# A change to a kernel

A Trainium2 kernel in Tile. Each change is traced through the code before it is run; then its result is given, and at the end why.

## The inputs

From the reference program:

~~~python
D_MODEL = 1024
BATCH = 1
SEQ = 1024
DEPTH = 1
N_META = 16
HGRN_HEAD_V = 128
HGRN_WIDTH = D_MODEL // 2
HGRN_HEADS = HGRN_WIDTH // HGRN_HEAD_V
HGRN_EXPAND = 128
HGRN_KDIM = HGRN_HEADS * HGRN_EXPAND
CHUNK = 64
POOL_WINDOWS = (2, 4, 8, 16)
POOL_GROUPS = len(POOL_WINDOWS)
POOL_WIDTH = D_MODEL // 2
POOL_GROUP_DIM = POOL_WIDTH // POOL_GROUPS
D_FF = 2816
CONV_WIDTH = 3
EPS = 1e-6
LOG_FLOOR = 1e-30
SPLITS = (HGRN_KDIM, HGRN_KDIM, HGRN_WIDTH, HGRN_WIDTH, POOL_WIDTH, D_MODEL, D_MODEL)
IN_COLS = sum(SPLITS)
kernel_name = "hybrid_hgrn2_pool_convffn_trunk"
_drawn_inputs = setup_inputs
def setup_inputs(seed: int = 0) -> dict:
    key = jax.random.key(seed)
    ks = jax.random.split(key, 24)
    nrm = lambda k, shape, s: jax.random.normal(k, shape, jnp.float32) * s
    gain = lambda k, shape: 1.0 + nrm(k, shape, 0.05)
    return {
        "x": nrm(ks[0], (BATCH, SEQ, D_MODEL), 1.0),
        "meta_tokens": nrm(ks[1], (N_META, D_MODEL), 1.0),
        "mix_norm_pre": gain(ks[2], (DEPTH, D_MODEL)),
        "mix_norm_post": gain(ks[3], (DEPTH, D_MODEL)),
        "w_in": nrm(ks[4], (DEPTH, D_MODEL, IN_COLS), D_MODEL ** -0.5),
        "hgrn_lower_bounds": nrm(ks[5], (DEPTH, HGRN_KDIM), 0.5),
        "hgrn_out_norm": gain(ks[6], (DEPTH, HGRN_WIDTH)),
        "w_branch_hgrn": nrm(ks[7], (DEPTH, HGRN_WIDTH, D_MODEL), HGRN_WIDTH ** -0.5),
        "pool_proj": nrm(ks[8], (DEPTH, POOL_GROUPS, POOL_GROUP_DIM, POOL_GROUP_DIM), POOL_GROUP_DIM ** -0.5),
        "pool_scale": gain(ks[9], (DEPTH, POOL_WIDTH)),
        "w_branch_pool": nrm(ks[10], (DEPTH, POOL_WIDTH, D_MODEL), POOL_WIDTH ** -0.5),
        "w_out": nrm(ks[11], (DEPTH, D_MODEL, D_MODEL), D_MODEL ** -0.5),
        "ffn_norm_pre": gain(ks[12], (DEPTH, D_MODEL)),
        "ffn_norm_post": gain(ks[13], (DEPTH, D_MODEL)),
        "ffn_w_gate": nrm(ks[14], (DEPTH, D_MODEL, D_FF), D_MODEL ** -0.5),
        "ffn_w_up": nrm(ks[15], (DEPTH, D_MODEL, D_FF), D_MODEL ** -0.5),
        "ffn_conv_w": nrm(ks[16], (DEPTH, CONV_WIDTH, D_FF), CONV_WIDTH ** -0.5),
        "ffn_conv_b": nrm(ks[17], (DEPTH, D_FF), 0.02),
        "ffn_w_down": nrm(ks[18], (DEPTH, D_FF, D_MODEL), D_FF ** -0.5),
    }
def setup_inputs(seed=0):
    import zlib
    import numpy as np
    out = dict(_drawn_inputs(seed))
    spreads = {}
    factors = {'ffn_conv_b': 4.908}
    for name, (base, spread) in spreads.items():
        noise = np.random.default_rng([zlib.crc32(name.encode()), seed]).standard_normal(out[name].shape)
        drawn = base * np.exp(spread * noise) if base else spread * noise
        out[name] = __import__('jax').numpy.asarray(drawn.astype(out[name].dtype))
    for name, factor in factors.items():
        out[name] = (out[name] * factor).astype(out[name].dtype)
    return out
~~~

## The kernel

This version passes the check below. Parts that the changes do not touch are left out, as marked.

~~~python
from contextlib import ExitStack, nullcontext
import concourse.bass as bass
import concourse.tile as tile
from concourse import mybir
from concourse.masks import make_identity
from concourse._compat import with_exitstack
F32 = mybir.dt.float32
F32R = mybir.dt.float32r
U8 = mybir.dt.uint8
AF = mybir.ActivationFunctionType
ALU = mybir.AluOpType
P = 128
D = 1024
SEQ = 1024
NM = 16
L = SEQ + NM
KD = D // P
HALO = 2
T0 = NM - HALO
TQ = L - T0
CW = TQ // 3
TILES = ((0, 1), (2, 3, 4), (5, 6, 7))
KS = (range(8), range(7, -1, -1), range(8))
LAST = 2
LATE_ON_POOL = tuple(HALO + i * P for i in (4, 5, 6))
SEAM = (("W", "W", "W", "W", "W", "W", "0.take", "1.take 0.add W 0.square m.join 0.norm 1.add 1.square 1.norm"),
        ("", "0.feat | W 1.load", "W 1.feat m.joined m.take", "W m.add m.square", "W m.norm", "W", "m.feat 2.take 2.add", "2.square 3.take 2.norm 3.add", "W 3.square 4.take 3.norm 4.add 4.square 4.norm"),
        ("2.load", "W 2.feat", "W", "3.feat W quarters", "4.feat W 4.sums 4.t2 4.neg", "W 4.t1 4.b22",
         "5.take 4.d3 5.add 4.t3", "5.square 6.take 5.norm 6.add 4.t4", ""))
SEAM4 = ("6.square 5.feat 7.take 6.norm 7.add", "7.square 5.sums 7.norm", "6.feat 5.t2 5.neg 6.sums", "", "7.feat 6.t2 6.neg 7.sums", "7.t2 5.t1 6.t1", "", "7.neg 7.t1 5.b22", "6.b22 5.d3 6.d3 7.b22", "5.t3 7.d3 6.t3 7.t3 5.t4 6.t4 7.t4")
HEADS = 4
NCH = 8
FF = 2816
KF = FF // P
POOL_WINDOWS = (2, 4, 8, 16)
EPS = 1e-6
LOG_FLOOR = 1e-30
KT = 6
HT = 514
HN = HT - HALO
HP = 528
HO = 16 - HALO
EARLY = 4
BEGUN_GATES = 6
SUMS_AT = {5: (2,), 6: (2, 1), 8: (3,), 9: (1,), 11: (4,), 13: (3,), 14: (1,), 15: (4,), 16: (0,), 17: (0,)}
FM_SLOTS = 26
LP = 1088
U0 = LP - L
NRAW = 3
ZA = 4
# ... lines 51 to 57 stand in the diff
CH_Q = [(0, CW), (CW, CW), (2 * CW, CW)]
class Traced:
    def __init__(self, engine):
        self.engine, self.last = engine, None
    def __getattr__(self, name):
        method = getattr(self.engine, name)
        if not callable(method) or name == "dma_start":
            return method
        def issue(*a, **k):
            self.last = method(*a, **k)
            return self.last
        return issue
@with_exitstack
def trunk_kernel(ctx: ExitStack, tc: tile.TileContext, x, meta_tokens, mix_norm_pre,
                 mix_norm_post, w_in, hgrn_lower_bounds, hgrn_out_norm, w_branch_hgrn,
                 pool_proj, pool_scale, w_branch_pool, w_out, ffn_norm_pre, ffn_norm_post,
                 ffn_w_gate, ffn_w_up, ffn_conv_w, ffn_conv_b, ffn_w_down, out):
    nc = tc.nc
    act, dve, pool_e, pe = Traced(nc.scalar), Traced(nc.vector), nc.gpsimd, nc.tensor
    cnt = [0]
    const = ctx.enter_context(tc.tile_pool(name="const", bufs=1))
    upool = ctx.enter_context(tc.tile_pool(name="upool", bufs=2))
    wst = ctx.enter_context(tc.tile_pool(name="wst", bufs=3))
    PSUM = bass.MemoryType.PSUM
    stage = {}
    def open_pool(key, bufs, space=bass.MemoryType.SB):
        stage[key] = ExitStack()
        cnt[0] += 1
        stage[key, "p"] = stage[key].enter_context(
            tc.tile_pool(name=f"{key}{cnt[0]}", bufs=bufs, space=space, reuse_waits="tile"))
    def close_pool(*keys):
        for key in keys:
            stage[key].close()
    dram = ctx.enter_context(tc.tile_pool(name="dram", bufs=1, space=bass.MemoryType.DRAM))
    def nm(s):
        cnt[0] += 1
        return f"{s}_{cnt[0]}"
    def slot(n, dtype=F32, name="s"):
        return stage["fm", "p"].tile([P, n], dtype, tag="fm", name=nm(name), padded_shape=[P, LP])
    def ubig(dtype, name, n=KD * LP):
        return upool.tile([P, n], dtype, tag="u", name=nm(name), padded_shape=[P, KD * LP])
    def bank(name="ps"):
        return stage["ps", "p"].tile([P, 512], F32, tag="ps", name=nm(name))
    def pair(name):
        return stage["pf", "p"].tile([P, 1024], F32, tag="pf", name=nm(name))
    def pair_banks(name="pt"):
        t = pair(name)
        return t[:, :512], t[:, 512:]
    def wraw_tile():
        return wst.tile([P, 1024], F32, tag="wraw", name=nm("wraw"), bufs=NRAW)
    def small(shape, name, tag, bufs=4):
        return sm.tile(shape, F32, tag=tag, name=nm(name), bufs=bufs)
    def rr(a):
        return a.bitcast(F32)
    open_pool("fm", FM_SLOTS)
    stage["sm"] = ExitStack()
    sm = stage["sm"].enter_context(tc.tile_pool(name="sm", bufs=4))
    open_pool("ps", 8, PSUM)
    grow = slot(P, name="grow")
    nc.scalar.dma_start(grow[:KD], mix_norm_pre.rearrange("o (k p) -> (o k) p", p=P) if len(mix_norm_pre.shape) == 2
                        else mix_norm_pre.rearrange("(k p) -> k p", p=P))
    eps_t = const.tile([P, 1], F32, name="eps_t")
    dve.memset(eps_t, EPS)
    act.activation(small([P, 1], "std", "ns"), eps_t, AF.Sqrt)
    ident = const.tile([P, P], F32, name="ident")
# ... lines 123 to 140 left out
        raw = wst.tile([P, n_k * n_c], F32, tag="wraw", name=nm("wraw"), bufs=NRAW, padded_shape=[P, 1024])
# ... lines 142 to 158 left out
    class Loader:
        def __init__(self, srcs, get=wsplit, first=None):
            self.srcs, self.get, self.got, self.at = srcs, get, [], 0
            self.ahead(first)
        def ahead(self, n=None):
            while len(self.got) < min(len(self.srcs), self.at + (n or AHEAD)):
                self.got += self.get(*self.srcs[len(self.got)])
        def next(self):
            self.at += 1
            return self.got[self.at - 1]
# ... lines 169 to 179 left out
    def proj_parts(w, col, n_k, xs, chunks, ws=None, name="pj", by_bank=0, cuts=(), ks=None):
# ... lines 181 to 184 left out
        for at, k in enumerate(ks or range(n_k - by_bank)):
# ... lines 186 to 198 left out
    class Strassen:
# ... lines 200 to 212 left out
        def ahead(self, n):
            while len(self.got) < min(len(self.seq), self.at + n):
                i = len(self.got)
                if i % 2 == 0 and i // 2 < len(self.kept):
                    parts_, tags = self.kept[i // 2]
                    both = [wst.tile([P, 1024], F32R, tag=t, name=nm(t), bufs=NRAW if t == "wraw" else 3) for t in tags]
                    for t, src in zip(both, parts_):
                        self.loaded = nc.sync.dma_start(rr(t), src)
                    for j in range(2):
                        self.got.append([t[:, j * 512 : j * 512 + 512].rearrange("p (k c) -> p k c", k=4) for t in both])
# ... lines 223 to 231 left out
                self.got.append((hi, lo))
# ... lines 233 to 238 left out
        def load_unit(self, u):
# ... lines 240 to 243 left out
            for h in range(2):
# ... lines 245 to 247 left out
                ab.append(v)
# ... lines 249 to 258 left out
        def operand(self, u, p):
            if (u, "first") in self.raws and p in ("P1", "P2"):
                return self.raws[u, "first"][p == "P2"]
            if p in ("P1", "P2", "P4"):
                return self.raws[u, "raw"][("P1", "P2", "P4").index(p)]
            return self.sums[u][("P5", "P6", "P7", "P3").index(p)]
# ... lines 265 to 308 left out
        def rest(self, u, between=None, load=None):
            def then(p):
                for f in (between or {}).get(p, ()):
# ... lines 312 to 330 left out
        def finish(self, at=0):
# ... lines 332 to 339 left out
    class Gates:
# ... lines 341 to 344 left out
        def __init__(self, units, run, early, quarters, base, halo, put):
# ... lines 346 to 354 left out
            self.when, self.ends = {"P6": [], "P5": []}, []
# ... lines 356 to 366 left out
        def load_unit(self, u):
# ... lines 368 to 371 left out
            for h in range(2):
# ... lines 373 to 375 left out
                ab.append(v)
            self.raws[u, "raw"] = ab[0][:, :, :P], ab[0][:, :, P:], ab[1][:, :, :P], ab[1][:, :, P:]
        def operand(self, u, p, hi, lo):
            if (u, "first") in self.raws and p in ("P1", "P2"):
                src = self.raws[u, "first"][p == "P2"]
            else:
# ... lines 382 to 391 left out
                src = {"P1": a11, "P2": a12, "P4": a22, "P7": a21}.get(p)
# ... lines 393 to 396 left out
        def ahead(self, n):
            while len(self.got) < min(len(self.seq), self.step + n):
# ... lines 399 to 405 left out
                self.got.append((hi, lo))
        def product(self, u, p, onto=None):
            assert self.seq[self.step] == (u, p)
            x = pair(p) if onto is None else onto
            self.step += 1
            whi, wlo = self.got[self.step - 1]
            q = self.MOVING[p]
            c0, o0, n = self.span(u, p) if p != "P7" else (0, self.inner(u), HN)
            cuts = [(c0, o0, 512 - o0), (c0 + 512 - o0, 512, n - 512 + o0)][: 1 + (n + o0 > 512)]
            go = dict(skip_group_check=onto is not None)
            for k in range(4):
                xh, xl = (self.bq[q + h][k * len(self.bq[q + h]) // 4] for h in "hl")
                kk = k % xh.shape[1]
                xh, xl = xh[:, kk, :], xl[:, kk, :]
                for c, o, w in cuts:
                    d = x[:, o : o + w]
                    pe.matmul(d, whi[:, k, :], xh[:, c : c + w], start=(k == 0 and onto is None), stop=False, **go)
                    pe.matmul(d, whi[:, k, :], xl[:, c : c + w], start=False, stop=False, **go)
                for c, o, w in cuts:
                    pe.matmul(x[:, o : o + w], wlo[:, k, :], xh[:, c : c + w], start=False, stop=(k == 3), **go)
            return x
        def span(self, u, p="P1"):
            if p in self.SECOND:
                return 0, 0, HN
            n = self.halo(u)
            return self.base - n, (512 - HN // 2 - n if n else 0), n + HN
        def inner(self, u):
            return 512 - HN // 2 if self.halo(u) else 0
        def at(self, u, x, p="P1"):
            if p == "P7":
                return x[:, self.inner(u) : self.inner(u) + HN]
            _, o, n = self.span(u, p)
            return x[:, o : o + n]
        def out(self, u, i, h):
            n = HN if h else HN + self.halo(u)
            if self.units_kind(u) == "V":
                if (u, i) not in self.outs:
                    self.outs[u, i] = slot(NM + L, name="vz")
                t0 = NM + (HF if h else 0)
                return self.outs[u, i][:, t0 : t0 + n]
            if (u, "h", h) not in self.outs:
                self.outs[u, "h", h] = slot(2 * HP, name="go")
            return self.outs[u, "h", h][:, i * HP : i * HP + n]
        def share(self, e, i, n, name):
            if (e, name) not in self.shared:
                self.shared[e, name] = slot(2 * HP, name=name)
            return self.shared[e, name][:, i * HP : i * HP + n]
        def begin(self, e):
            xs = []
            n = [self.span(e + i)[2] for i in range(2)]
            for i in range(2):
                xs.append(self.product(e + i, "P1"))
                self.p1s[e + i] = self.share(e // 2, i, n[i], "p1")
                act.copy(self.p1s[e + i], self.at(e + i, xs[i]))
                self.ahead(self.lead)
                yield
            for i in range(2):
                u = e + i
                self.product(u, "P2", xs[i])
                self.outs[u, "c11"] = self.share(e // 2, i, n[i], "c11")
                self.put(u, 0, 0, self.at(u, xs[i]), None, self.outs[u, "c11"])
                self.ahead(self.lead)
                yield
        def rest(self, u, load=None):
            begun = u < self.early
            x = None
            def end(p=None):
                if u == self.run[-1] and p == "P6":
                    load_ahl()
                self.then()
                self.ahead(self.lead)
                if self.when.get(p):
                    self.when[p].pop(0)()
                self.background()
            if not begun:
                c11 = self.out(u, 0, 0)
                x = self.product(u, "P1")
                act.copy(c11, self.at(u, x))
                end()
                y = self.product(u, "P2")
                self.put(u, 0, 0, c11, self.at(u, y), c11)
                end()
            x = self.product(u, "P6", x)
            c12, c22 = self.out(u, 0, 1), self.out(u, 1, 1)
            n = self.halo(u)
            xo = self.at(u, x)[:, n:]
            if begun:
                p1 = self.p1s[u]
                dve.tensor_tensor(c12, p1[:, n:], xo, ALU.add)
            else:
                act.copy(c12, xo)
            end("P6")
            z = self.product(u, "P5")
            if begun:
                dve.tensor_tensor(c22, p1[:, n:], self.at(u, z, "P5"), ALU.add)
            else:
                act.copy(c22, self.at(u, z, "P5"))
            end("P5")
            self.product(u, "P7", x)
            self.put(u, 1, 1, c22, self.at(u, x, "P7"), c22)
            end()
            self.product(u, "P3", z)
            self.put(u, 0, 1, c12, self.at(u, z, "P3"), c12)
            if load is not None:
                self.load_unit(load)
            end()
            self.product(u, "P4", x)
            c21 = self.out(u, 1, 0)
            if begun:
                self.put(u, 1, 0, p1, self.at(u, x), c21)
            else:
                self.put(u, 1, 0, self.at(u, x), None, c21)
            end()
    def halves_tmp(n):
        t = slot(8 * n, name=nm("tt"))
        return [t[:, i * 4 * n : (i + 1) * 4 * n].rearrange("p (k t) -> p k t", k=4) for i in range(2)]
    def parts(q, d, bq):
        n = 4 // len(bq[q])
        return [(slice(i * n, (i + 1) * n), t[:, :, d]) for i, t in enumerate(bq[q])]
    def put(q, src, d, eng, bq=None):
        for (ks, hi), (_, lo) in zip(parts(q + "h", d, bq or fq), parts(q + "l", d, bq or fq)):
            act.copy(hi, src[:, ks])
            eng.tensor_tensor(lo, src[:, ks], rr(hi), ALU.subtract)
    def row_rstd(ssq, rows, tag):
        std = small([P, 1], "std", tag + "s")
        act.activation(std[:rows], ssq[:rows], AF.Sqrt, bias=eps_t[:rows], scale=1.0 / D)
        rstd = small([P, 1], "rstd", tag + "r")
        dve.reciprocal(rstd[:rows], std[:rows])
        return rstd
    def norm_steps(row, rows, gbc):
        ssq = small([P, 1], "ssq", "nq")
        un = slot(D, name="un")
        act.activation(un[:rows], row[:rows], AF.Square, accum_out=ssq[:rows])
        rstd = row_rstd(ssq, rows, "n")
        yield un
        for j in range(2):
            n = slice(j * 512, (j + 1) * 512)
            dve.scalar_tensor_tensor(un[:rows, n], row[:rows, n], rstd[:rows], gbc[:rows, n], ALU.mult, ALU.mult)
            yield un
# ... lines 545 to 567 left out
    row_tiles = [(0, NM)] + [(NM + P * i, P) for i in range(NCH)]
    def load_row(t0, rows):
        row = slot(D, name="row")
        src = meta_tokens[:, :] if t0 == 0 else x[0, t0 - NM : t0 - NM + rows, :]
        loaded_row.append(nc.sync.dma_start(row[:rows], src))
# ... lines 573 to 581 left out
    rows_in.append(load_row(*vtiles[1]))
# ... lines 583 to 587 left out
    NPR = 4 * KF + 3 * HEADS
    for at, n, src in ((0, 3 * KF, ffn_conv_w[0].rearrange("j (f p) -> (j f) p", p=P)),
                       (3 * KF, KF, ffn_conv_b[0].rearrange("(f p) -> f p", p=P)),
                       (4 * KF, HEADS, hgrn_lower_bounds[0].rearrange("(h p) -> h p", p=P)),
                       (4 * KF + HEADS, HEADS, hgrn_out_norm[0].rearrange("(h p) -> h p", p=P)),
                       (4 * KF + 2 * HEADS, HEADS, pool_scale[0].rearrange("(h p) -> h p", p=P))):
# ... lines 594 to 597 left out
    lbt, ong, psc = (par[:, 4 * KF + i * HEADS : 4 * KF + (i + 1) * HEADS] for i in range(3))
    lb = const.tile([P, HEADS], F32, name="lb")
    oml = const.tile([P, HEADS], F32, name="oml")
    def params():
# ... lines 602 to 604 left out
        gam = const.tile([P, HEADS], F32, name="gam")
        gsum = const.tile([P, HEADS], F32, name="gsum")
# ... lines 607 to 618 left out
    def split_wi(raw):
# ... lines 620 to 625 left out
        wi.append((hi, lo))
# ... lines 627 to 665 left out
    vd = dram.tile([NCH, P, 512], F32, name="vscr")
# ... lines 667 to 671 left out
    SB = 32
    masks = {}
    mbase = const.tile([P, SB], U8, name="mbase")
# ... lines 675 to 678 left out
    pool_e.affine_select(out=mtmp, in_=mtmp, compare_op=ALU.is_ge, fill=0.0, base=0,
                         pattern=[[-2, P // 2], [0, 2]], channel_multiplier=1)
    pool_e.affine_select(out=mtmp, in_=mtmp, compare_op=ALU.is_ge, fill=0.0, base=0,
                         pattern=[[2, P // 2], [1, 2]], channel_multiplier=-1)
    for w in (P // 2, SB):
        pool_e.tensor_tensor(mtmp[:, :w], mtmp[:, :w], mtmp[:, w : 2 * w], ALU.add)
    pool_e.tensor_copy(mbase, mtmp[:, :SB])
    for i, h in enumerate(l for l in LEVELS if l < SB):
        mt = mtmps[:, P + i * P // 2 : P + (i + 1) * P // 2]
        pool_e.memset(mt, 1.0)
        pool_e.affine_select(out=mt, in_=mt, compare_op=ALU.is_ge, fill=0.0, base=0,
                             pattern=[[-2 * h, P // (2 * h)], [0, h]], channel_multiplier=1)
        pool_e.affine_select(out=mt, in_=mt, compare_op=ALU.is_ge, fill=0.0, base=h - 1,
                             pattern=[[2 * h, P // (2 * h)], [0, h]], channel_multiplier=-1)
        for w in (SB, SB // 2):
            pool_e.tensor_tensor(mt[:, :w], mt[:, :w], mt[:, w : 2 * w], ALU.add)
        masks[h] = const.tile([P, SB // 2], U8, name=f"mask{h}")
        pool_e.tensor_copy(masks[h], mt[:, : SB // 2])
    HF = NM + HN
    M0 = 2 * NM
    def V(c, h):
        return heads[h]["v"][:, c * P : (c + 1) * P]
    def blocks(t, lo, h):
        return t[:, lo : NM + L].rearrange("p (b two h) -> p b two h", two=2, h=h)
    heads = [dict() for _ in range(HEADS)]
    fdr, kdr = (dram.tile([HEADS, P, NM + L], F32, name=n) for n in ("fscr", "kscr"))
    kbdr = dram.tile([HEADS, P, SEQ], F32, name="kbscr")
    qdr = dram.tile([HEADS, P, TQ], F32, name="qscr")
    sgd, od, old = (dram.tile([HEADS, P, TQ], F32, name=n) for n in ("gscr", "oscr", "olscr"))
    def put_f(m, half, g):
        n = HN if half else HF
        both = slot(2 * HP, name="fk")
        f, k = both[:, :n], both[:, HP : HP + n]
        act.activation(f, g, AF.Sigmoid)
        act.activation(k, g, AF.Sigmoid, scale=-1.0)
        act.activation(f, f, AF.Identity, bias=lb[:, m : m + 1], scale=oml[:, m : m + 1])
        act.activation(k, k, AF.Copy, scale=oml[:, m : m + 1])
        t0 = NM + (HF if half else 0)
        f2, k2 = (t[:, n - HN :].rearrange("p (b two) -> p b two", two=2) for t in (f, k))
        kb = g[:, n - HN :]
        b2 = kb.rearrange("p (b two) -> p b two", two=2)
        def one():
            dve.tensor_scalar(f, f, LOG_FLOOR, None, ALU.max)
            act.copy(b2[:, :, 0], k2[:, :, 0])
            for t, d in ((f, fdr), (k, kdr)):
                nc.sync.dma_start(d[m][:, t0 : t0 + n], t)
                if not half:
                    nc.sync.dma_start(d[m][:, :NM], t[:, :NM])
        def two():
            dve.reciprocal(b2[:, :, 1], f2[:, :, 1])
            dve.tensor_tensor(b2[:, :, 1], b2[:, :, 1], k2[:, :, 1], ALU.mult)
            nc.sync.dma_start(kbdr[m][:, half * HN : half * HN + HN], kb)
        gates.later(one, two)
    def head_load(h):
        t = heads[h]
        for n_ in ("q", "kb", "f", "k"):
            t[n_] = slot(NM + L, name=n_)
        nc.sync.dma_start(t["f"], fdr[h])
        nc.sync.dma_start(t["q"][:, NM + T0 :], qdr[h])
        nc.sync.dma_start(t["kb"][:, M0:], kbdr[h])
        nc.sync.dma_start(t["k"], kdr[h])
    def head_steps(h):
        t = heads[h]
        f, k, kb, q = (t.pop(n_) for n_ in ("f", "k", "kb", "q"))
        q2, f2 = (t_[:, M0:].rearrange("p (b two) -> p b two", two=2) for t_ in (q, f))
# ... lines 744 to 750 stand in the diff
        yield
        def grow(lv):
            lo = 0 if lv < NM else M0
            kc, fc, qc, fq_ = blocks(k, lo, lv), blocks(f, lo, lv), blocks(q, M0, lv), blocks(f, M0, lv)
            n, nq = (NM + L - lo) // (2 * lv), SEQ // (2 * lv)
            dve.tensor_tensor(kc[:, :, 0, :], kc[:, :, 0, :], fc[:, :, 1, :1].to_broadcast([P, n, lv]), ALU.mult)
            if lv == 1:
                dve.tensor_tensor(q2, q2, fq_[:, :, 0, :].to_broadcast([P, nq, 2]), ALU.mult)
            else:
                dve.tensor_tensor(qc[:, :, 1, :], qc[:, :, 1, :], fq_[:, :, 0, :1].to_broadcast([P, nq, lv]), ALU.mult)
            dve.tensor_tensor(fc[:, :, 0, :1], fc[:, :, 0, :1], fc[:, :, 1, :1], ALU.mult)
        def level_mm(lv):
            ps = bank("sl")
            for c in range(NCH):
                t0 = M0 + c * P
                if lv >= SB:
                    for i in range(P // (2 * lv)):
                        s_, n = t0 + 2 * lv * i, 2 * lv * i
                        pe.matmul(ps[n : n + lv, c * lv : (c + 1) * lv], k[:, s_ : s_ + lv], q[:, s_ + lv : s_ + 2 * lv],
                                  start=True, stop=True)
                    continue
                for n in range(0, P, SB):
                    own = slice(t0 + n, t0 + n + SB)
                    rhs = q[:, own].rearrange("p (b two h) -> p b two h", two=2, h=lv)[:, :, 1, :]
                    pe.matmul(ps[n : n + SB, c * SB // 2 : (c + 1) * SB // 2], k[:, own], rhs, start=True, stop=True)
            return ps
        def level_out(lv, ps):
            if lv >= SB:
                o3 = sc.rearrange("p (c t) -> p c t", c=NCH)
                p3 = ps[:, : NCH * lv].rearrange("p (c h) -> p c h", c=NCH)
                for i in range(P // (2 * lv)):
                    n = 2 * lv * i
                    act.copy(o3[n : n + lv, :, n + lv : n + 2 * lv], p3[n : n + lv])
                return
            o4 = near.rearrange("p (c b two h) -> p c b two h", c=NCH, two=2, h=lv)[:, :, :, 1, :]
            p4 = ps[:, : NCH * SB // 2].rearrange("p (c b h) -> p c b h", c=NCH, h=lv)
            nb = SB // (2 * lv)
            m4 = masks[lv].rearrange("p (o b h) -> p o b h", o=1, h=lv).to_broadcast([P, NCH, nb, lv])
            dve.copy_predicated(o4, m4, p4)
        ps = bank("sb")
        for c in range(NCH):
            for n in range(0, P, SB):
                own = slice(M0 + c * P + n, M0 + c * P + n + SB)
                pe.matmul(ps[n : n + SB, c * SB : (c + 1) * SB], kb[:, own], q[:, own], start=True, stop=True)
        grow(1)
# ... lines 796 to 803 stand in the diff
                                  vd[:, :, h * P : (h + 1) * P].rearrange("c p v -> p c v"))
        for lv in LEVELS:
            ps = level_mm(lv)
            if lv == NM:
                for i in range(HALO):
                    pe.matmul(ps[:NM, 256 + i : 257 + i], k[:, i * NM : (i + 1) * NM],
                              q[:, NM + T0 + i : NM + T0 + i + 1], start=True, stop=True)
                act.copy(scm, ps[:NM, 256 : 256 + HALO])
            if lv == SB:
                pe.transpose(ps[:NM, 384:512], k[:, NM:M0], ident)
                pe.matmul(ps[:, 320 : 320 + HALO], vmeta, scm, start=True, stop=True)
                act.copy(ktm, ps[:NM, 384:512])
                act.copy(om, ps[:, 320 : 320 + HALO])
            grow(lv)
            level_out(lv, ps)
            if lv == SB // 2:
                for n in range(0, P, SB):
                    act.copy(sc.rearrange("p (c t) -> p c t", c=NCH)[n : n + SB, :, n : n + SB], n3[n : n + SB])
            yield
        kt = slot(NCH * P, name="kt")
        for j in range(2):
            pt = bank("pt")
            for i in range(4):
                t0 = M0 + (4 * j + i) * P
                pe.transpose(pt[:, i * P : (i + 1) * P], k[:, t0 : t0 + P], ident)
            act.copy(kt[:, j * 512 : (j + 1) * 512], pt)
            yield
        st = slot(NCH * P, name="st")
        for j in range(2):
            ps = bank("ds")
            if j == 0:
                pe.matmul(ps[:, :P], ktm, vmeta, start=True, stop=True)
            cs = range(3) if j == 0 else range(3, NCH - 1)
            for c in cs:
                i = (c + 1) % 4
                pe.matmul(ps[:, i * P : (i + 1) * P], kt[:, c * P : (c + 1) * P], V(c, h), start=True, stop=True)
            if j == 0:
                act.copy(st[:, :P], ps[:, :P])
            for c in cs:
                i, t0 = (c + 1) % 4, M0 + c * P
                dve.scalar_tensor_tensor(st[:, (c + 1) * P : (c + 2) * P], st[:, c * P : (c + 1) * P],
                                         f[:, t0 : t0 + 1], ps[:, i * P : (i + 1) * P], ALU.mult, ALU.add)
            yield
        o = slot(TQ, name="o")
        act.copy(o[:, :HALO], om)
        for j in range(2):
            ps = bank("po")
            for i in range(4):
                c = 4 * j + i
                t0 = M0 + c * P
                pe.matmul(ps[:, i * P : (i + 1) * P], V(c, h), sc[:, c * P : (c + 1) * P], start=True, stop=False)
                pe.matmul(ps[:, i * P : (i + 1) * P], st[:, c * P : (c + 1) * P], q[:, t0 : t0 + P],
                          start=False, stop=True)
            act.copy(o[:, HALO + j * 512 : HALO + (j + 1) * 512], ps)
            if j == 0:
                yield
        t.clear()
        sg = slot(TQ, name="sg")
        nc.sync.dma_start(sg, sgd[h])
        rs = slot(TQ, name="rs")
        act.activation(rs, o, AF.Square)
        rh, rl = split(rs, "r")
        dve.scalar_tensor_tensor(o, o, ong[:, h : h + 1], sg, ALU.mult, ALU.mult)
        yield
        for lo, n in CH_Q:
# ... lines 869 to 874 left out
        def ln():
            with tc.issue_after(act.last.ins):
                act.activation(rs, rs, AF.Ln, bias=eps_t)
            gates.when["P5"].append(exp)
# ... lines 879 to 885 left out
        def fin():
            ahl[h] = split(o, "a")
            if h >= HEADS - KEEP_HEADS:
# ... lines 889 to 891 left out
        gates.when["P6"].append(ln)
    def load_ahl():
        for h in range(HEADS - KEEP_HEADS):
# ... lines 895 to 898 left out
    phi, plo = [None] * HEADS, [None] * HEADS
    def post_v(g, vz):
# ... lines 901 to 903 left out
        def one():
            cur.append(slot(L, name="s1"))
# ... lines 906 to 926 left out
    def post_pp(g, pp):
        a, b_ = (uhi_f[:, (2 * g + i) * LP : (2 * g + i) * LP + TQ] for i in range(2))
# ... lines 929 to 938 left out
    def ghalo(u):
        return NM if GUNITS[u][0] in "FV" else HALO
# ... lines 941 to 943 left out
        at = slice(n, n + HN) if h else slice(0, n)
# ... lines 945 to 974 left out
    def job(kind, i):
# ... lines 976 to 979 left out
        if kind == "BA":
            return (wblock(w_branch_hgrn[0], 0, HEADS, i * P, P), HEADS, a_x, CH_Q, lambda r: post_branch(sas, i, r))
        return (wblock(w_branch_pool[0], 0, HEADS, i * P, P), HEADS, p_x, CH_Q, lambda r: post_branch(sbs, i, r))
# ... lines 983 to 986 left out
    def keep(*what, lo=None):
        tiles_ = [wst.tile([P, 1024], F32R, tag="whi", name=nm("whi"))]
        tiles_.append(wst.tile([P, 1024], F32R, tag="wlo", name=nm("wlo")) if lo is None else lo)
        at = [KEPT.index(key) for key, _ in what]
        with behind():
            for i, (_, src) in enumerate(what):
# ... lines 993 to 999 left out
        for h, t in enumerate(tiles_):
            if len(at) == 2 and at[1] == at[0] + 1 and at[0] % 2 == 0:
                owed.append((kept[at[0] // 2][h], rr(t)))
                continue
            for i, n in enumerate(at):
                c = (n % 2) * 512
                owed.append((kept[n // 2][h][:, c : c + 512], rr(t)[:, i * 512 : (i + 1) * 512]))
    owed = []
    def pay():
        while owed:
            nc.sync.dma_start(*owed.pop(0))
    def keep_first(u):
        raw = wst.tile([P, 1024], F32R, tag="wraw", name=nm("wraw"), bufs=NRAW)
# ... lines 1013 to 1016 left out
    def keep_unit(u, w):
        ab = []
        for h in range(2):
            t = wraw_tile().rearrange("p (k c) -> p k c", k=4)
            nc.sync.dma_start(t, wblock(w, 4 * h, 4, 0, 2 * P))
            ab.append(t)
# ... lines 1023 to 1044 left out
    def halo_sums(bq, d):
# ... lines 1046 to 1049 left out
        t4 = small([P, 4 * n], "t4", f"t4{n}", 1).rearrange("p (k t) -> p k t", k=4)
# ... lines 1051 to 1091 left out
    with tc.manual_schedule(engines={E.Activation, E.DVE, E.PE}):
# ... lines 1093 to 1095 left out
        gcol = small([P, KD], "gcol", "gcol")
        wi += [tuple(wst.tile([P, 1024], F32R, tag=t, name=nm(t)) for t in ("whi", "wlo")) for _ in range(3)]
        wi.append((slot(1024, F32R, "wihi"), slot(1024, F32R, "wilo")))
# ... lines 1099 to 1103 left out
        def sq(i):
            ssq = small([P, 1], "ssq", "nq")
# ... lines 1106 to 1171 left out
        mm_(0, 4, 5)
        hi_(1, 4, 5)
        lo_(1, 4, 5)
        hi_(0, 6, 7)
        wi_hi(3)
        mm_(1, 4, 5)
        lo_(0, 6, 7)
        wi_lo(3)
        hi_(1, 6, 7)
        lo_(1, 6, 7)
        mm_(0, 6, 7)
        mm_(1, 6, 7)
        v_norm(2)
        v_norm(3)
        for i in range(2):
            v_feat(2 + i)
            v_norm(4 + i)
        for i in range(2):
            v_out(vb[i], vtiles[i][0])
        for i in range(2, len(vtiles)):
            ps = bank("pv")
            for k in range(KD):
                v_mm(ps, vtiles[i][0], k)
            if i < 5:
                v_feat(i + 2)
            if i == 5:
                v_feat(7)
                v_feat(8)
            v_norm(i + 4)
            if i == 3:
                params()
            if i == 5:
                for q in ("t2", "t3", "t4"):
                    two_halves(gq, q, NM)
                sums = [gate_steps(d) for d in ds]
            if i == len(vtiles) - 1:
                with tc.issue_after(loaded_row[-1].ins):
                    gates.load_first(0)
                    gates.load_first(1)
                gates.ahead(2)
            for j in SUMS_AT.get(i, ()):
                next(sums[j], None)
            v_out(ps, vtiles[i][0])
        gates.load_first(2)
        gates.ahead(4)
        close_pool("ps")
        open_pool("pf", 3, PSUM)
        open_pool("ps", 2, PSUM)
        gates.load_first(3)
        at = 8
        for e in range(0, BEGUN_GATES, 2):
            p = gates.begin(e)
            for n in range(4):
                if n < 2 and e + 2 < BEGUN_GATES and e + 2 + n > 3:
                    gates.load_first(e + 2 + n)
                if n == 0 and e + 2 >= BEGUN_GATES:
                    gates.load_unit(GRUN[0])
                next(p)
                at += 1
                if at == 10:
                    dve.tensor_tensor(vm_hl[:NM], vm_hl[:NM], vm_low[:NM], ALU.add)
                    nc.sync.dma_start(vmd, vm_hl[:NM])
                for j in SUMS_AT.get(at, ()):
                    next(sums[j], None)
            next(p, None)
# ... lines 1237 to 1255 stand in the diff
        gates.load_unit(GRUN[1])
        for i, u in enumerate(GRUN):
            gates.rest(u, *GRUN[i + 2 : i + 3])
        gates.background(99)
        assert len(ahl) == HEADS and all(next(g_, 0) == 0 for g_ in gens) and len(gens) == HEADS
    close_pool("ps", "pf")
    open_pool("ps", 8, PSUM)
    jobs_ = [(k, i) for k, i in order if k[0].isupper()]
    branch = [o_ for o_ in jobs_ if o_[0] in ("BA", "BB")]
    loads_ = []
    for o_ in jobs_:
        n = branch.index(o_) if o_ in branch else 0
        loads_.append(tuple(job(*p_)[0] for p_ in branch[n - n % 2 : n - n % 2 + 2]) if o_ in branch else job(*o_)[:1])
    def wsplit_pp(src):
        (hi, lo), = wsplit(src, HEADS, P)
        return [(hi[:, g : g + 1], lo[:, g : g + 1]) for g in range(HEADS)]
    loader = Loader(loads_, lambda *a: wsplit_pp(*a) if len(a) == 1 else wsplit2(*a), first=1)
    def split_z(c, k):
        n = len(TILES[c]) * P
        a = HALO + TILES[c][0] * P
        zc = slot(2 * n + (2 * HALO if c == 0 else 0), F32R, "zc")
        zh, zl = zc[:, :n], zc[:, n : 2 * n]
        act.copy(zh, z[k][:, a : a + n])
        dve.tensor_tensor(zl, z[k][:, a : a + n], rr(zh), ALU.subtract)
        if c == 0:
            zm = zc[:, 2 * n :]
            act.copy(zm[:, :HALO], z[k][:, :HALO])
            dve.tensor_tensor(zm[:, HALO:], z[k][:, :HALO], rr(zm[:, :HALO]), ALU.subtract)
            return zh, zl, zm
        return zh, zl
    z0 = []
    with tc.manual_schedule(engines={E.PE}):
        for kind, i in order:
            if kind == "w":
                keep_first(i) if i < EARLY else next(keeps[i - EARLY])
                continue
            src, n_k, xs, chunks, post = job(kind, i)
            if kind in ("BA", "BB"):
                at = branch.index((kind, i))
                for b_, m in branch[at : at + 2] if at == 0 else branch[at + 1 : at + 2]:
                    load_gate(sas if b_ == "BA" else sbs, b_ == "BB", m)
            ws = loader.next()
            if (kind, i) == ("BB", KD - 1):
                z0 = [split_z(0, k) for k in range(ZA)]
            banks = proj(None, 0, n_k, xs, chunks, ws=ws, name="p" + kind.lower(),
                         by_bank=2 if (kind, i) == ("BB", KD - 1) else 0,
                         ks=(2, 3, 0, 1) if kind == "BA" else None)
            loader.ahead()
            pay()
            post(banks)
            mark()
            if kind == "BB":
                dve.tensor_tensor(sas[i], sas[i], sbs[i], ALU.add)
                z[i] = sas[i]
    urgent.clear()
    if TRUNC:
        close_pool("ps", "sm", "fm")
        return
    hs = dram.tile([TQ, D], F32, name="hscr")
    close_pool("ps")
    open_pool("pf", 4, PSUM)
    fq, v1 = {}, None
    for name, names in (("v1", ("b11h", "b11l", "b21h", "b21l")), ("v2", ("b22h", "b22l", "t1h", "t1l"))):
        n, o = (HP, HO) if name == "v1" else (HN, 0)
        t = ubig(F32R, name)[:, : 16 * n].rearrange("p (i k t) -> p i k t", i=4, k=4)
        v1 = v1 or t
        fq.update({q: [t[:, i, :, o : o + (HT if o else HN)]] for i, q in enumerate(names)})
    def add_quarters(*names):
        for q in names:
            two_halves(fq, q, HALO)
        halo_sums(fq, slice(0, HALO))
# ... lines 1327 to 1342 left out
    class Mixer:
        def __init__(self):
            self.uses, self.loads, held = [], [], []
            for c in range(3):
                for k in KS[c]:
                    if k not in held:
                        self.loads.append((c, k))
                        held = (held + [k])[-AHEAD:]
                    self.uses.append(max(i for i, l in enumerate(self.loads) if l[1] == k))
# ... lines 1352 to 1354 left out
        def ahead(self):
            while len(self.got) < len(self.loads):
                if len({j for j in self.uses[self.at :] if j < len(self.got)}) == AHEAD:
                    break
                self.got.append(wo_load(*self.loads[len(self.got)]))
# ... lines 1360 to 1363 left out
        def next(self):
            self.at += 1
            return self.parts[self.uses[self.at - 1]]
    wo = Mixer()
    def load_res(t0):
        row = slot(D, name="row2")
        if t0 == 0:
            nc.sync.dma_start(row[:HALO], meta_tokens[T0:NM, :])
        else:
            nc.sync.dma_start(row, x[0, t0 - HALO : t0 - HALO + P, :])
        return row
    def t_tmp(n, name):
        return slot(n, name=nm(name))
    def to_quarters(un, t_at, n, pt, eng):
# ... lines 1378 to 1389 left out
        d = slice(s_.start + HALO, s_.stop + HALO)
# ... lines 1391 to 1420 left out
    def mix_meta(at, w, x_):
        zm = z_at[at][2]
        for j in range(2):
            n = slice(j * 512, (j + 1) * 512)
            for m, w_ in ((2 * HALO, w[0]), (HALO, w[1]))[:: -1 if at else 1]:
                pe.matmul(x_[:m, n], zm[:, :m], w_[:, n], start=(at == 0 and m > HALO), stop=(at == KD - 1),
                          skip_group_check=True)
    class Row:
        def __init__(self, t0, n, x_):
            self.t0, self.n, self.x, self.todo = t0, n, x_, {}
        def join(self):
            both, self.low = slot(D, name="pmh"), slot(D, name="pml")
            act.copy(both[: 2 * HALO], self.x[: 2 * HALO])
            nc.sync.dma_start(self.low[:HALO], both[HALO : 2 * HALO])
            self.x = both
        def joined(self):
            dve.tensor_tensor(self.x[:HALO], self.x[:HALO], self.low[:HALO], ALU.add)
        def take(self):
            n = self.n
            self.m, self.ssq = slot(D, name="m1"), small([P, 1], "ssq2", "mq", 6)
# ... lines 1441 to 1443 left out
        def root(self, n, tag):
            self.std = small([P, 1], "std", tag + "s")
            act.activation(self.std[:n], self.ssq[:n], AF.Sqrt, bias=eps_t[:n], scale=1.0 / D)
        def scale(self, n, tag):
            rstd = small([P, 1], "rstd", tag + "r")
# ... lines 1449 to 1455 left out
        def square(self):
            n, self.ssq, self.un = self.n, small([P, 1], "ssq", "nq"), slot(D, name="un")
# ... lines 1458 to 1464 left out
    def load_rows(*tiles):
        rows.update({t0: load_res(t0) for t0 in (HALO + i * P if i is not None else 0 for i in tiles)})
# ... lines 1467 to 1482 left out
    def sum_w(k):
# ... lines 1484 to 1487 left out
        for n, (d, src) in enumerate(((0, up_[:, 1]), (1, dn[:, 1]), (3, wsum[k][:, 0]), (2, wsum[k][:, 3]))):
            later.append((tick[0] + (1, 1, 2, 3)[n], wsum[k][:, d], src))
# ... lines 1490 to 1540 left out
    ffn = Strassen([((ffn_w_up if up else ffn_w_gate)[0], 2 * j * P) for j, up in UNITS], RUN, EARLY, fq,
                   HALO, lambda u: 0 if UNITS[u][1] else HALO, put_ffn, whole_ffn)
# ... lines 1543 to 1571 left out
    def prep(s_, k):
        if not big:
            big.append(ubig(F32, "acc", 8 * SEQ).rearrange("p (k c) -> p k c", k=8))
            big.append(ubig(F32R, "rot", 8 * SEQ).rearrange("p (k c) -> p k c", k=8))
# ... lines 1576 to 1582 left out
    z_at.update(enumerate(z0))
# ... lines 1584 to 1588 left out
    def begin(c):
        for i in TILES[c]:
            R[i] = Row(HALO + i * P, P, pair("pm"))
    def step(c, at, *first):
        w = wo.next()
# ... lines 1594 to 1614 left out
    with tc.manual_schedule(engines={E.PE, E.Activation, E.DVE, E.Pool}):
        for i in ("m", 0, 1):
            R[i] = Row(0 if i == "m" else HALO + i * P, HALO if i == "m" else P, pair("pm"))
        for c in range(3):
# ... lines 1619 to 1625 left out
            for j in range(LAST):
                ws.append(wo.next())
                next_z(1)
            for n_, i in enumerate(TILES[c]):
                for j in range(LAST):
                    mix_tile(c, KD - LAST + j, ws[j], R[i].x, i - TILES[c][0])
                if n_ + 1 == len(TILES[c]):
# ... lines 1633 to 1638 left out
                elif c == 2 and n_ == 1:
                    ffn.ahead(4)
                run(*SEAM[c][KD - LAST + n_].split())
# ... lines 1642 to 1667 left out
    ssq4 = const.tile([P, 2, NCH], F32, name="ssq4")
    NT = NCH // 2
# ... lines 1670 to 1673 left out
    def multiply(banks, ops, first, last, tiles=range(NT)):
# ... lines 1675 to 1686 left out
        held[k] = (hi[:, :512], lo[:, :512]), (hi[:, 512:], lo[:, 512:])
    items = [(s_, k) for s_ in range(3) for k in range(KH)]
    held = {}
# ... lines 1690 to 1696 left out
    def load_h(t):
        hrow[t] = slot(D, name="hrow")
        nc.sync.dma_start(hrow[t], hs[HALO + t * P : HALO + (t + 1) * P, :])
# ... lines 1700 to 1704 left out
    def finish(t, left, right):
        std = small([P, 1], "std", "fstd")
        act.activation(std, ssq4[:, 0, t : t + 1], AF.Sqrt, bias=ssq4[:, 1, t : t + 1], scale=1.0 / D)
        rstd = small([P, 1], "rstd", "frstd")
        dve.reciprocal(rstd, std)
        row = hrow[t]
        for j, src in enumerate((left, right)):
# ... lines 1712 to 1759 left out
    for n, k in enumerate(range(KT, KH)):
# ... lines 1761 to 1777 left out
    sums4 = small([P, 1], "sums4", "mq", 6)
    with tc.manual_schedule(engines={E.Activation, E.DVE}):
        for t in range(NT):
            left = lefts[t % 2]
            for i, (ps, n) in enumerate(pieces if t == NT - 1 else ((banks[t], slice(0, 512)),)):
# ... lines 1783 to 1800 left out
def kernel(**inputs):
# ... lines 1802 to 1808 left out
    for name in _INS:
        a = _np.ascontiguousarray(inputs[name])
        arrays[f"in_{name}_dram"] = a
        args.append(nc.dram_tensor(f"in_{name}_dram", a.shape, _mybir.dt.from_np(a.dtype), kind="ExternalInput").ap())
    for i, (shape, dtype) in enumerate(_OUTS):
        dt = _mybir.dt.from_np(_np.dtype(dtype))
        args.append(nc.dram_tensor(f"out_{i}_dram", shape, dt, kind="ExternalOutput").ap())
# ... lines 1816 to 1820 left out
~~~

## The check

Each version is built for the chip and then run in the instruction-level simulator with its race detector on. The run must end, and the outputs must be finite and agree with the reference within bounds. A version can fail by a data race, a semaphore race, a deadlock, NaN or inf, wrong values, a read of memory that it has not written, or a refusal by the build. The simulator fills memory that was never written with NaN and refuses most reads of bytes that still belong to an earlier tile. Tile gives a tile its slot at its first write; tiles of one tag take their slots in the order in which the code first writes them, while other ready work may be reordered; a deadlock over slots is found when the kernel is built. The race detector takes semaphore waits and drains, with what follows from them, as order. Queue order serves between TensorE's matmuls and transposes, except in the row-tile case below; on another engine it does not order a compute instruction's write after an earlier compute instruction's read, whatever the distance. It also counts as data races, when nothing orders them, two engines on one PSUM bank and 32-partition quadrant, reads included; two matmuls from different row tiles of one tiling mode into one bank and quadrant; and two Pool instructions in which different Q7 cores both read or both write the same 16 partitions, the cores being counted from each operand's start partition. A wait on an engine's compute instruction covers its earlier compute instructions. Most reads of SBUF or PSUM bytes last written under another tensor's name are refused, padding included.

## Change 1, to the kernel above

~~~diff
--- before.py
+++ after.py
@@ -51,7 +51,7 @@
 AHEAD = 3
 ORDER = ("BA0 w0 BA1 w1 BA2 w2 BA3 w3 PP0 PP1 PP2 PP3 BA4 w4 BA5 w4 BA6 w4 BA7 BB0 w5 BB1 w5 BB2 w5 BB3 w5 "
          "BB4 BB5 BB6 BB7")
-HSTART, HLOAD, HPERIOD, HSTEPS = 19, 12, 15, 14
+HSTART, HLOAD, HPERIOD, HSTEPS = 19, 24, 30, 14
 KEEP_HEADS = 2
 TRUNC = False
 CH_ALL = [(0, 348), (348, 346), (694, 346)]
@@ -744,7 +744,8 @@
         dve.tensor_tensor(q2[:, :, 1], q2[:, :, 1], f2[:, :, 1], ALU.mult)
         pool_e.memset(f[:, NM - 1 : NM], 1.0)
         pool_e.memset(k[:, NM - 1 : NM], 0.0)
-        sc, near = slot(NCH * P, name="sc"), small([P, NCH * SB], "near", "near", 1)
+        sc_, near = slot(LP, name="sc"), small([P, NCH * SB], "near", "near", 2)
+        sc = sc_[:, : NCH * P]
         n3 = near.rearrange("p (c t) -> p c t", c=NCH)
         pool_e.memset(near, 0.0)
         pool_e.memset(sc, 0.0)
@@ -796,8 +797,8 @@
         dve.copy_predicated(n3, mbase.rearrange("p (o t) -> p o t", o=1).to_broadcast([P, NCH, SB]),
                             ps[:, : NCH * SB].rearrange("p (c t) -> p c t", c=NCH))
         yield
-        scm, vmeta, ktm, om = (small(sh, n_, n_, 1) for n_, sh in
-                               (("scm", [NM, HALO]), ("vmeta", [NM, P]), ("ktm", [NM, P]), ("om", [P, HALO])))
+        vmeta, ktm = (small([NM, P], n_, n_, 2) for n_ in ("vmeta", "ktm"))
+        scm, om = (sc_[:n_, NCH * P + i * HALO : NCH * P + (i + 1) * HALO] for i, n_ in enumerate((NM, P)))
         v = t["v"] = slot(NCH * P, name="vh")
         nc.sync.dma_start(vmeta, vmd[:, h * P : (h + 1) * P])
         nc.sync.dma_start(v.rearrange("p (c v) -> p c v", c=NCH),
@@ -1237,19 +1238,24 @@
     hs_ = [-HSTART]
     def head_slot():
         n, hs_[0] = hs_[0], hs_[0] + 1
-        h, i = divmod(n - 4, HPERIOD)
+        p, i = divmod(n - 4, HPERIOD)
         if n == 0:
             head_load(0)
+            head_load(1)
         if n < 4:
             return
-        if h < HEADS and i < HSTEPS:
-            if i == 0:
-                gens.append(head_steps(h))
-            next(gens[h])
-            if i == HLOAD and h + 1 < HEADS:
-                head_load(h + 1)
-        if 0 < h <= HEADS and i < 2:
-            next(gens[h - 1], None)
+        if 0 < p <= 2 and i < 4:
+            next(gens[2 * p - 2 + i % 2], None)
+        if i % 2:
+            return
+        i //= 2
+        if p < 2 and i < HSTEPS:
+            for h in (2 * p, 2 * p + 1):
+                if i == 0:
+                    gens.append(head_steps(h))
+                next(gens[h])
+            if p == 0 and i in (HLOAD // 2, HLOAD // 2 + 1):
+                head_load(2 + i - HLOAD // 2)
     gens = []
     gates.then = head_slot
     with tc.manual_schedule(engines={E.PE}):
~~~

### Trace

1. The diff, in order.
 - Constants: `HLOAD` 12→24, `HPERIOD` 15→30; `HSTART` 19 and `HSTEPS` 14 are kept.
 - `sc` becomes a view of `sc_ = slot(LP)` (tag "fm", still one slot); `near` goes to two buffers in `sm`.
 - `scm`, `om` move from `sm` to columns 1024:1026 and 1026:1028 of `sc_`; `vmeta`, `ktm` get two buffers.
 - `head_slot` drives heads in pairs (0,1), then (2,3), on even slots, with the tail nexts at i = 0..3. Heads 0 and 1 load at n = 0, head 2 at raw i = 24, head 3 at raw i = 26.

2. Views of `sc_`. Columns reach 1024 + 4 = 1028, inside LP = 1088. `pool_e.memset(sc, 0.0)` covers 0:1024 only. `scm` rows 0..15 are written by `act.copy(scm, ps[:NM, 256 : 256 + HALO])` before the matmul that reads them. `om` gets all 128 rows from `act.copy(om, ps[:, 320 : 320 + HALO])` before `act.copy(o[:, :HALO], om)`. All bytes belong to one tensor, `scm` and `om` start at partition 0, and the dtype is F32 as before. Closed.

3. `near`, `vmeta`, `ktm` with two buffers. Heads 0 and 1 take one each. Heads 2 and 3 first write `near` at n = 34 (p = 1, i = 0), after heads 0 and 1 last read it at level SB/2. No third live user appears. Growth is 1024 + 512 + 512 bytes less the two small tiles, about 2 KB. The const and `sm` allocations are partly left out, so no total can be formed.

4. Generator indices. At p = 0, i//2 = 0 the code appends gens[0], gens[1] and steps both; at p = 1 it does so for gens[2], gens[3]. Tail: p = 1, i = 0..3 gives gens 0, 1, 0, 1; p = 2 gives 2, 3, 2, 3. Each generator gets 14 + 2 nexts, as before. Closed.

5. Does the run have enough slots? The last next is at n = 4 + 63 = 67, so 87 calls are needed where 85 were. A begun unit makes 5 `end` calls, another makes 7. IN_COLS without v is 4096 columns, 16 units of 256: 6·5 + 10·7 = 100 calls if GRUN holds them all. The `ln` of heads 2 and 3 then needs two later P6 ends. With begun units first these fall at calls 88 and 95, and P5 at 89 and 96. That is just enough, on the assumption that GRUN has this order, which is left out.

6. Is head 1 loaded before its DRAM data is traced? At n = 0 (call 19) four begun units would have ended. Head 1 shares its 256-column units with head 0, and head 0 was already loaded there. But its (1,0) part comes with P4, the last product, and `put_f` defers its DMA through `gates.later`, while `end` calls `self.then()` before `self.background()`. Whether F0 is early enough depends on GRUN, left out. Heads 2 and 3 load at n = 28 and 30, where head 2 used to load at 31. This stays possible, not shown.

7. PSUM. "ps" has two banks in this phase. Every printed step takes a bank and drains it before its yield, so pairing does not hold two across yields. Closed for the printed lines.

8. The "fm" slots, FM_SLOTS = 26. First the standing users. `for q in ("t2", "t3", "t4"): two_halves(gq, q, NM)` makes quarter sums. `product` reads `self.bq[q + h]` for "h" and "l" as lists of tiles, with `k * len(...) // 4` picking the tile. A half of four k blocks is at most 2·HP = 1056 floats, one slot of 1088. Two halves times h and l is 4 slots for each q, so 12 slots for three. `upool` has only two buffers of KD·LP, which suit the original hi and lo. `two_halves` itself is left out, but its name and these shapes point to 12 "fm" slots held while gate products read them. That leaves about 14.

9. Before the change, at h = 0, i = 12: the running head holds q, sc, v, st, o (k died with `kt`, f with `st`, kt after the last "ds" matmul), which is 5. `head_load(1)` adds 4: 9. A gate unit's two "go" tiles make 11, within 14.

10. After the change, same stage, n = 28 (raw i = 24, i//2 = 12). Both heads hold q, sc, v, st, o: 10. `head_load(2)` first writes f, q, kb, k: 14. The gate unit in progress holds `self.outs[u, "h", h]`, two "go" slots: 16 against 14. Before that, at the `st` step each head has q, f, sc, v, kt, st: 12, plus 2 is 14, already full. At n = 0, eight loads stand beside the p1 shares of begun units and the tiles of the unit in progress, also near 14.

11. Can the excess resolve by waiting? Slots of one tag are granted in first-write order, so once a tile of `head_load(2)` waits, every later "fm" first write stands behind it. To release q, sc, v, st of heads 0 and 1, the PE must run the j = 1 "po" matmuls traced at n = 30. PE is under manual_schedule, so it first runs the gate products traced between. Those use "pf" with 3 buffers, each freed by copies and puts into "go" or other "fm" tiles. When such an output is new, for example `act.copy(c11, self.at(u, x))` of the next unit, its slot stands behind the waiting load, the PSUM pair is not freed, and PE does not reach the "po" matmuls. That is a cycle.

12. If call 47 (n = 28) falls mid-unit, the two intervening products may reuse outputs already given a slot, and j = 1 may be reached. Then step 13 takes sg, rs and the split tiles for both heads while `head_load(3)` adds 4 more at the same n = 30: o, sg, rs and rs's split, about 4 to 5 each, plus 8 loaded, is 16 to 18, plus "go" 2. The next unit's outputs queue behind this, while heads 0 and 1 keep `rs` and `o` until their `ln`, `exp` and `fin`. `ln` and `exp` are popped only at P6 and P5 ends, and the second head of a pair waits one unit longer than the first. Heads 2 and 3 then add sc and v. So the overrun returns even if the first point slips by.

13. Weighing. The operand changes, buffer counts and generator indices close. An early DRAM read by head 1 and a tight finish stay possible. The strongest finding is that pairing heads doubles the live "fm" slots while FM_SLOTS stays 26, about 12 of them apparently held by t2..t4. The demand exceeds the rest, and the release lies behind PE work that itself needs slots. The forecast is a deadlock over slots, found when the kernel is built; the doubt is the left-out `two_halves` and GRUN.

Verdict before the run: it deadlocks (chance of passing: 20 in 100).

### Result

The version deadlocked.

~~~text
DeadlockException: Deadlock detected!
Tile wraw_346_3273 (needed by I-3274, InstDMACopy from kernel.py::375) is waiting for a slot of tag 'wraw' of pool 'wst' (bufs=3); all of that tag's slots are held by wraw_314_3005, wraw_315_3007, wraw_345_3271.
Tile kb_358_3314 (needed by I-3319, InstDMACopy from kernel.py::738) is waiting for a slot of tag 'fm' of pool 'fm1' (bufs=26); all of that tag's slots are held by f_341_3217, f_359_3315, k_342_3218, kb_340_3216, o_335_3191, o_337_3203, q_339_3215, q_357_3313, rh_350_3289, rh_355_3308, rl_351_3290, rl_356_3309, rs_349_3287, rs_354_3306, t2h_110_657, t2h_111_658, t2l_112_659, t2l_113_660, t3h_114_661, t3h_115_662, t3l_116_663, t3l_117_664, t4h_118_665, t4h_119_666, t4l_120_667, t4l_121_668.
If the tiles on a line above must be live at the same time, raise bufs= for their tag or give some of them another tag.
  line 1822, in kernel: with _tile.TileContext(nc, schedule_with_timeline_sim=True) as tc:
~~~

## Trying a fix

Step 12 found this fault. The `fm` line shows t2..t4 holding 12 slots, o, rs, rh and rl of heads 0 and 1 holding 8, head 2's load 4 and head 3's `q_357` and `f_359` 2: 26. `kb_358` waits. A repair can empty those tails before loading the next pair.

~~~diff
--- before.py
+++ after.py
@@ -52,5 +52,5 @@
 ORDER = ("BA0 w0 BA1 w1 BA2 w2 BA3 w3 PP0 PP1 PP2 PP3 BA4 w4 BA5 w4 BA6 w4 BA7 BB0 w5 BB1 w5 BB2 w5 BB3 w5 "
          "BB4 BB5 BB6 BB7")
-HSTART, HLOAD, HPERIOD, HSTEPS = 19, 24, 30, 14
+HSTART, HLOAD, HPERIOD, HSTEPS = 19, 32, 34, 14
 KEEP_HEADS = 2
 TRUNC = False
@@ -475,5 +475,5 @@
                 self.then()
                 self.ahead(self.lead)
-                if self.when.get(p):
+                for _ in range(len(self.when.get(p, ()))):
                     self.when[p].pop(0)()
                 self.background()
@@ -1238,5 +1238,8 @@
     hs_ = [-HSTART]
     def head_slot():
-        n, hs_[0] = hs_[0], hs_[0] + 1
+        n = hs_[0]
+        if n == HLOAD + 4 and len(ahl) < 2:
+            return
+        hs_[0] = n + 1
         p, i = divmod(n - 4, HPERIOD)
         if n == 0:
@@ -1245,6 +1248,9 @@
         if n < 4:
             return
-        if 0 < p <= 2 and i < 4:
-            next(gens[2 * p - 2 + i % 2], None)
+        if p < 2 and 2 * HSTEPS - 1 <= i < 2 * HSTEPS + 3:
+            next(gens[2 * p + (i + 1) % 2], None)
+        if p == 0 and i == HLOAD:
+            head_load(2)
+            head_load(3)
         if i % 2:
             return
@@ -1255,6 +1261,4 @@
                     gens.append(head_steps(h))
                 next(gens[h])
-            if p == 0 and i in (HLOAD // 2, HLOAD // 2 + 1):
-                head_load(2 + i - HLOAD // 2)
     gens = []
     gates.then = head_slot
~~~

The tails now follow at n = 31 to 34, one P6 end takes both `ln` calls, and the next pair loads only after two `fin` calls, so the first pair's 8 slots are free by then. The second pair peaks at 12 slots; with t2..t4 and two "go" tiles that is exactly 26. Left-out `post_v` slots could exceed it. Without a pause the last tail is at n = 68; each waiting call delays it, and too many would break the closing assertion. Chance of passing: 52 in 100.

The patched version was refused by the build.

~~~text
AssertionError: 
  line 1827, in kernel: trunk_kernel(tc, *args)
  line 1270, in trunk_kernel: assert len(ahl) == HEADS and all(next(g_, 0) == 0 for g_ in gens) and len(gens) == HEADS
~~~

### A second try, on top of the first

The run does not reach the slot check, so the first cause stands untested; the first patch fell short. Its new pause in `head_slot` returned at n = 36 while `len(ahl) < 2`. Now the assertion after the GRUN loop fails, which wants 4 entries in `ahl` and 4 exhausted generators. Most likely the pause ate the remaining calls: the left-out end of `fin` may take a spilled head's entry out of `ahl` again, so that 2 is never reached, or `fin` comes too late. The pause has to go, and a fixed delay to take its place. The failing version traced to the end with one `ln` per P6 end, queued by n = 66 and 67. Its second P6 end was thus at least 5 calls later, at n = 71 or after. With all queued `ln` taken at one P6 end, a last tail at n = 71 still fits: start at 41, load at 40.

~~~diff
--- before.py
+++ after.py
@@ -52,5 +52,5 @@
 ORDER = ("BA0 w0 BA1 w1 BA2 w2 BA3 w3 PP0 PP1 PP2 PP3 BA4 w4 BA5 w4 BA6 w4 BA7 BB0 w5 BB1 w5 BB2 w5 BB3 w5 "
          "BB4 BB5 BB6 BB7")
-HSTART, HLOAD, HPERIOD, HSTEPS = 19, 32, 34, 14
+HSTART, HLOAD, HPERIOD, HSTEPS = 19, 36, 37, 14
 KEEP_HEADS = 2
 TRUNC = False
@@ -1238,8 +1238,5 @@
     hs_ = [-HSTART]
     def head_slot():
-        n = hs_[0]
-        if n == HLOAD + 4 and len(ahl) < 2:
-            return
-        hs_[0] = n + 1
+        n, hs_[0] = hs_[0], hs_[0] + 1
         p, i = divmod(n - 4, HPERIOD)
         if n == 0:
~~~

The pair's last tail falls at n = 71, so the assertion should hold. Heads 2 and 3 load at n = 40, six slots after the first pair's last tail; likely P6 and P5 ends at n = 34 and 35 let `fin` free o and rs first. The second pair still peaks at 12 slots beside t2..t4, leaving 2 for a unit's outputs. Other holders in left-out `post_v` code, or a later `fin`, could bring the slot deadlock back. Chance of passing: 56 in 100.

The patched version passed the check.

The patched version passed, so the slot deadlock is gone and the closing assertion holds; it was not run on a chip. The patch cures the fault: the first pair's tails come before both loads. It gives up prefetching heads 2 and 3 beside the first pair's last steps. That the pause on `ahl` broke the assertion fits both runs, but how `fin` treats `ahl` was guessed from left-out lines. No run tested the `ln` hunk alone. `FM_SLOTS` is another place, if SBUF has room.

## Why change 1 failed

Slots of one tag go in the order of first writes, so a load that waits for a slot must find its releases in work that does not itself stand behind that wait: work traced before it, or later work that needs no slot behind it. Before the change, at a load one running head's tiles, not two heads' tiles, stood beside the next head's. In change 1, `head_load(3)` is traced at n = 30, after both heads took o, rs, rh and rl and before their tails at n = 34 to 37 and the `ln`, `exp` and `fin` calls that follow them.

The `wraw` line of the message is not a second cause: neither patch changes `NRAW` or the `load_unit` calls, and the patched version passed.

The second fault was in the first try's pause. `head_slot` is called once per `end`, a fixed number of times, so every call that returns early is taken from the later steps, and the closing assertion needs them all. A fixed delay has a known last step.

On a chip. The build stops while the instructions are being ordered, so no program exists and nothing reaches a chip.

The trace in hindsight. Step 12 decided it, on step 8's inferred twelve: "about 4 to 5 each, plus 8 loaded, is 16 to 18"; the message gives 4 each, so 16.

Step 10's "16 against 14" at n = 28 was not the deadlock: all four of head 2's tiles hold slots, so any wait there ended, as step 12 allowed. Step 11's cycle did not close at that point, and no "go" tile is listed.

Step 5's "calls 88 and 95" and "89 and 96" count from 0, as "call 19" at n = 0 and "call 47" at n = 28 do; after 30 begun ends they are right, if GRUN has the assumed order, which is not printed.

The message bears out step 8's twelve slots for t2..t4. Step 6's early read is not settled for the failing version; the patched version keeps `head_load(1)` at n = 0 and passed. The patched version, with its last tail at n = 71, met the closing assertion.

To carry over. When a change runs two generators in step over one slot tag, count the live tiles at each prefetch, long-held operands included, and check that the work releasing them is traced before the prefetch's first write, or at least does not depend on a slot asked for after it. When a repair delays steps that a fixed number of calls drives, check that enough calls remain.
